# A change to a kernel

A Trainium2 kernel in raw Bass. Each change is traced through the code before it is run; then its result is given, and at the end why.

## The inputs

From the reference program:

~~~python
D_MODEL = 2048
BATCH = 1
SEQ = 256
DEPTH = 1
ATTN_HEAD_DIM = 64
D_ATTN = D_MODEL // 2
N_ATTN_HEADS = D_ATTN // ATTN_HEAD_DIM
ROT_DIM = ATTN_HEAD_DIM // 4
ROPE_THETA = 500000.0
DILATED_PATTERNS = ((128, 1), (512, 4), (2048, 16))
ATTN_BLOCK = 128
SSM_HEAD_DIM = 64
D_SSM = D_MODEL // 2
N_SSM_HEADS = D_SSM // SSM_HEAD_DIM
SSM_GROUPS = 4
SSM_STATE = 128
CONV_WIDTH = 4
SSD_CHUNK = 128
D_CONV = D_SSM + 2 * SSM_GROUPS * SSM_STATE
DT_MIN = 1e-3
DT_MAX = 1e-1
D_MIX = D_ATTN + D_SSM
D_IN = 3 * D_ATTN + D_SSM + D_CONV + N_SSM_HEADS
N_MEM = 256
N_CROSS_HEADS = 4
CROSS_HEAD_DIM = 128
D_CROSS = N_CROSS_HEADS * CROSS_HEAD_DIM
D_FF = 4 * D_MODEL
EPS = 1e-6
D_RNN = D_MODEL
RNN_BLOCKS = 16
RNN_BLOCK = D_RNN // RNN_BLOCKS
RNN_CONV = 4
LRU_C = 8.0
HEAD_DIM = 128
N_HEADS = D_MODEL // HEAD_DIM
N_KV_HEADS = 4
GROUP = N_HEADS // N_KV_HEADS
IDX_HEADS = 16
IDX_DIM = 64
TOPK_MAX = 256
Q_BLOCK = 128
ROPE_FRAC = 4
FFN_CONV = 3
LN_EPS = 1e-5
D_IN_2 = sum(SPLITS)
def setup_inputs(seed=0):
    out = dict(first_inputs(seed))
    for name, value in second_inputs(seed + 1).items():
        if name != "x":
            out[name + "_2"] = value
    return out
def setup_inputs(seed=0):
    import zlib
    import numpy as np
    out = dict(_drawn_inputs(seed))
    spreads = {}
    factors = {'g_cross': 6.183, 'g_mem': 4.419, 'g_cq': 4.916, 'g_ck': 6.498}
    for name, (base, spread) in spreads.items():
        noise = np.random.default_rng([zlib.crc32(name.encode()), seed]).standard_normal(out[name].shape)
        drawn = base * np.exp(spread * noise) if base else spread * noise
        out[name] = jnp.asarray(drawn.astype(out[name].dtype))
    for name, factor in factors.items():
        out[name] = (out[name] * factor).astype(out[name].dtype)
    return out
~~~

## The kernel

This version passes the check below. Parts that the changes do not touch are left out, as marked.

~~~python
from contextlib import ExitStack
import numpy as np
import concourse.bass as bass
from concourse import mybir
F32 = mybir.dt.float32
F32R = mybir.dt.float32r
I32 = mybir.dt.int32
ALU = mybir.AluOpType
ACT = mybir.ActivationFunctionType
AX_X = mybir.AxisListType.X
RAW = 5
RING = 4
# ... lines 13 to 33 left out
def col_layout():
    names = [("conv_w", 64), ("conv_b", 16), ("lru_ba", 16), ("lru_bi", 16), ("ffn_wg", 132), ("ffn_bg", 44),
# ... lines 36 to 38 left out
             ("ln1_b", 16), ("ffn_wu", 132), ("ffn_bu", 44), ("ln2_g", 16), ("ln2_b", 16)]
# ... lines 40 to 59 left out
def granules():
# ... lines 61 to 85 left out
    add("k2", 0, 8)
    add("v2", 0, 8)
    for job, n in (("q2", 4), ("xr", 4), ("gr", 4), ("rnn", 4), ("att", 4), ("w_out2", 4)):
        for c in range(n):
            add(job, c, 8)
    for r, (c0, n) in enumerate(ROUNDS):
        for c in range(c0, c0 + n):
            add("w_gate2", c, 8)
            add("w_lin2", c, 8)
        for c in range(4):
# ... lines 96 to 101 stand in the diff
ON_PE = {"norm_sum", "dt_rows", "dt_sums", "cb_pe", "xs_pe", "ssd_spread", "ssd_y", "ssm_sum",
         "ssm_spread", "qk_sum", "qk_spread", "qk_rot", "sm_qk", "sm_tr", "sm_av", "hn_sum", "hn_spread", "qi_rot",
         "kw_pe", "ix_qk", "lru_pe", "ln_mean", "ln_mrow", "ln_s1", "ln_s2", "ln_rows"}
class Bufs:
    def __init__(self, n, slots, wait):
        self.n, self.wait, self.load, self.booked, self.of, self.over = n, wait, [0] * slots, [], {}, {}
    def span(self, take, give):
        return range(take, max(give + self.wait, take + 1))
    def book(self, key, take, give, step, count):
        for t in self.span(take, give):
            self.load[t] += 1
            assert self.load[t] <= self.n, key
        self.booked.append((take, give, key, step, count))
# ... lines 115 to 121 left out
class Plan:
    def __init__(self):
# ... lines 124 to 137 left out
        for g in range(4, len(self.grans)):
            self.high_at.setdefault(self.slot[new - 1] + 3 if g == new + 3 else self.slot[g - 3], []).append(g)
            early, late = g - new in (2, 3), 4 <= g - new <= 8
            self.low_at.setdefault(self.slot[new - 1] + 3 if early else self.slot[g - 1 if late else g - 2], []).append(g)
        self.chunks = list(self.first)
        self.due, self.latest, self.count_of = {}, {}, {}
        self.T, self.P, self.B = Bufs(NT, self.slots, 1), Bufs(NP, self.slots, 1), Bufs(NB, self.slots, 0)
# ... lines 145 to 153 left out
    def chain(self, t, unit, steps, *bufs, apart=()):
        off = [0]
        for one, two in zip(steps, steps[1:]):
            off.append(off[-1] + (two not in ON_PE or one in ON_PE or two in apart))
        t = max([t] + [self.latest.get(step, 0) - o for step, o in zip(steps, off)])
        at = [(pool, key, off[steps.index(take)], steps.index(give)) for pool, key, take, give in bufs]
# ... lines 160 to 163 left out
        for pool, key, a, i in at:
            pool.book(key, t + a, t + off[i], steps[i], self.count_of[steps[i]])
# ... lines 166 to 176 left out
def norm_steps(P, n, sq):
    acc, add = None, 0
    for u, t in enumerate(sq):
# ... lines 180 to 186 left out
        else:
            was, add = add, max(t, add) + 1
            P.put(f"norm_add{n}", u, add)
            P.T.book(("norm", n, u), t, add, f"norm_add{n}", u)
# ... lines 191 to 193 left out
    end = P.chain(add + 2, n, ("norm_sum", "norm_rs", "norm_spread", "norm_row"),
                  (P.B, ("norm", n), "norm_sum", "norm_row"))
    for s in range(acc, add + 1):
        P.T.load[s] -= 1
    P.T.book(("norm", n, 0), acc, [t for t, x in P.due["norm_sum"].items() if n in x][0], "norm_sum", n + 1)
# ... lines 199 to 201 left out
def head_steps(P, u, t):
# ... lines 203 to 207 left out
    for H in heads(u):
        bufs += [(P.P, ("sm", H), "sm_max", "sm_tr"), (P.T, ("sm", H), "sm_copy", "sm_av"),
                 (P.B, ("sm_qk", H), "sm_qk", "sm_exp" if cross else "sm_max"),
                 (P.B, ("sm_tr", H), "sm_tr", "sm_copy"),
                 (P.B, ("sm_av", H), "sm_av", "co_l" if cross else "sm_out")]
    return P.chain(t, u, steps, *bufs, apart=("sm_tr",) if 4 <= u < 8 else ())
def ln_steps(P, l, job, c0, add, u0):
    e = [P.end(job, c0 + c) for c in range(4)]
    t = P.chain(e[0] + 3, l, ("ln_mean", "ln_mu", "ln_mrow", "ln_shiftrow"),
                (P.B, ("ln_mean", l), "ln_mean", "ln_shiftrow"))
# ... lines 218 to 221 left out
    for u in range(8):
# ... lines 223 to 225 left out
        if 1 <= u < 6:
            acc = max(acc, sq[u]) + 1
            P.put("ln_acc", (l, u), acc)
            P.T.book(("ln_sq", l, u), sq[u], acc, "ln_acc", 6 * l + u)
            if u == 1:
                one = acc
    P.put("ln_acc", (l, 6), acc + 1)
    s1 = max(acc + 3, e[3] - 1)
    late = max(s1 + 1, sq[7] + 1)
    P.put("ln_s1", l, s1)
    P.T.book(("ln_x", l), one, s1, "ln_s1", l + 1)
    P.T.book(("ln_sq", l, 0), sq[0], s1, "ln_s1", l + 1)
    for u in (6, 7):
        P.T.book(("ln_sq", l, u), sq[u], late, "ln_s2", l + 1)
# ... lines 240 to 245 stand in the diff
        P.put("ln_y", (l, u), t)
        if l == 0:
            P.put("ln_hi", u, t + 1)
            P.put("ln_lo", u, t + 1)
        P.put("ln_fin", (l, u), end)
        P.T.book(("ln_y", l, u), t, end, "ln_fin", 8 * l + u + 1)
def make_plan():
    P = Plan()
    E, T, B = P.end, P.T, P.B
    for f in range(8, 16, 2):
# ... lines 256 to 263 left out
    acs = P.chain(E("dt") + 1, 0, ("dt_copy", "dt_rows", "dt_x", "dt_exp", "dt_one", "dt_ln", "dt_end", "dt_sums",
                                   "dt_acs"),
                  (T, ("dt",), "dt_copy", "dt_rows"), (B, ("dt_rows",), "dt_rows", "dt_x"),
                  (B, ("dt_sums",), "dt_sums", "dt_acs"))
# ... lines 268 to 274 left out
    for j in range(8):
        t = E("qkqk"[j // 2], j // 4) + 1 + j % 2
        rope.append(P.chain(t, j, ("qk_scale", "qk_sq", "qk_sum", "qk_rs", "qk_wide", "qk_spread", "qk_gain", "qk_rot",
                                   "qk_rope"),
                            (T, ("qk", j), "qk_sq", "qk_rope"), (B, ("qk", j), "qk_sum", "qk_rope")))
# ... lines 280 to 282 left out
    for g in range(4):
        P.chain(conv + 1 + g, g, ("cb_pe", "cb_mask"), (B, ("cb", g), "cb_pe", "cb_mask"))
        xs = P.chain(max(acs, conv + 1) + g, g, ("xs_pe", "xs_mul"), (B, ("xs", g), "xs_pe", "xs_mul"))
    t = max(xs + 1, z0 + 1)
    for u in range(8):
        t = max(t, (z0, z0 + 1, z - 1, z)[u // 2] + 1)
        bufs = [(B, ("ssd_spread", u), "ssd_spread", "ssd_exp"), (T, ("ssd", u), "ssd_out", "ssd_out")]
        for h in (2 * u, 2 * u + 1):
            bufs += [(P.P, ("ssd", h), "ssd_exp", "ssd_y"), (B, ("ssd_y", h), "ssd_y", "ssd_out")]
        t = P.chain(t, u, ("ssd_spread", "ssd_exp", "ssd_mask", "ssd_y", "ssd_out"), *bufs) - 1
        if u % 2:
            ssm = P.chain(t + 4, u // 2, ("ssm_sq", "ssm_sum", "ssm_rs", "ssm_spread", "ssm_gain"),
                          (T, ("ssm", u // 2), "ssm_sq", "ssm_sum"), (B, ("ssm", u // 2), "ssm_sum", "ssm_gain"))
# ... lines 296 to 318 left out
    for u in range(4):
        P.chain(E(("w_ck", "w_cq")[u // 2]) + 1 + u % 2, u,
                ("hn_scale", "hn_sq", "hn_sum", "hn_rs", "hn_spread", "hn_gain"),
                (T, ("hn", u), "hn_sq", "hn_sum"), (B, ("hn", u), "hn_sum", "hn_gain"))
# ... lines 323 to 342 left out
    for u in range(4):
        qi = P.chain(E("qi", u // 2) + 1 + u % 2, u, ("qi_copy", "qi_rot", "qi_rope"),
                     (T, ("qi", u), "qi_rope", "qi_rope"), (B, ("qi", u), "qi_rot", "qi_rope"))
    P.chain(E("kiwi") + 1, 0, ("kw_copy", "kw_pe", "kw_wi", "kw_ki"), (T, ("kw",), "kw_copy", "kw_ki"),
            (B, ("kw_dup",), "kw_pe", "kw_ki"), (B, ("kw_tr",), "kw_pe", "kw_wi"))
    for u in range(8):
        bufs = []
        for h in (2 * u, 2 * u + 1):
            bufs += [(T, ("ix", h), "ix_relu", "ix_acc"), (B, ("ix", h), "ix_qk", "ix_relu")]
# ... lines 352 to 362 left out
    for u in range(8):
        t = E("gr", u // 2) + 1 + u % 2
        P.chain(t, u, ("gr_sq", "gr_poly", "gr_tanh", "gr_gelu"))
        T.book(("gr", u), t, t + 3 + GELU_WAIT[u], "gr_mul", u + 1)
# ... lines 367 to 372 left out
    for u in range(8):
        t = P.chain(E("xr", u // 2) + 1 + u % 2, u, ("xr_tap", "xr_taps"))
        steps = ("lru_pe", "lru_tanh", "lru_la", "lru_exp", "lru_m", "lru_sqrt", "lru_scan")
        t = P.chain(t + 2, u, steps, (B, ("lru", 2 * u), "lru_pe", "lru_tanh"), (B, ("lru", 2 * u + 1), "lru_pe", "lru_tanh"),
# ... lines 377 to 388 left out
        P.chain(max([s for s, x in P.due["at_mul"].items() if u in x][0], P.slot[P.first["att", 3] + u]) + 1, u,
                ("mg_hi", "mg_lo"))
    ln_steps(P, 0, "w_out2", 0, "add2", 0)
    for c in range(11):
        for b in range(2):
# ... lines 394 to 397 left out
            T.book(("gt", u), t, s + 2, "mu_mul", u + 1)
# ... lines 399 to 401 left out
    for bufs in (P.T, P.P, P.B):
        bufs.settle()
    return P
class Signals:
    def __init__(self, nc, ctx, plan):
        self.nc, self.ctx, self.plan, self.sems = nc, ctx, plan, {}
    def __getitem__(self, step):
        while step in SHARED:
            step = SHARED[step]
        if step not in self.sems:
            self.sems[step] = self.ctx.enter_context(self.nc.semaphore("s_" + step))
# ... lines 413 to 422 left out
    def wait_ge(self, sem, value):
        if self.seen.get(sem.name, 0) < value:
            self.seen[sem.name] = value
            self.e.wait_ge(sem, value)
# ... lines 427 to 435 left out
def two(x):
    return x.rearrange("p (a t) -> p a t", a=2)
def flat(x):
    return x.rearrange("p a t -> p (a t)")
def twice(x):
    return x.unsqueeze(1).to_broadcast([128, 2, 256])
def f32(x):
    return x.bitcast(F32)
def program(nc, A):
    CL, CN = cst_layout()
    VL, VN = col_layout()
    P = make_plan()
    ctx = ExitStack()
    with ctx:
# ... lines 450 to 455 left out
        stat = sb("stat", [128, 24])
        xT = sb("xT", [128, 16, 256])
# ... lines 458 to 461 left out
        rb = sb("rb", [128, 4, 256])
# ... lines 463 to 511 left out
        def V(name, i=0, n=1):
            a, _ = VL[name]
            return cols[:, a + i:a + i + n]
        def pair(x, u):
            return flat(x[:, 2 * u:2 * u + 2, :])
        def bank(job, c, b):
            return ps[2 * (P.chunks.index((job, c)) % 2) + b]
        def T(*key):
            return Ts[P.T.of[key]]
        def S(*key):
            return ps[4 + P.B.of[key]]
# ... lines 523 to 530 left out
        def free_S(on, *key):
            if P.B.over[key]:
                on.wait_ge(*s(*P.B.over[key]))
# ... lines 534 to 595 left out
        def sync(e):
# ... lines 597 to 601 left out
            for f in range(0, 16, 2):
                e.dma_start(xT[:, f:f + 2, :], A["xT"][:, f:f + 2, :]).then_inc(s[f"x{f // 2}"], 16)
# ... lines 604 to 612 left out
            for t in range(P.slots):
# ... lines 614 to 633 left out
                for l, u in P("ln_fin", t):
                    if l == 1:
                        on.wait_ge(*s("ln_fin", 8 + u + 1))
                        e.dma_start(A["out"][:, 2 * u:2 * u + 2, :], xT[:, 2 * u:2 * u + 2, :]).then_inc(s["out"], 16)
            on.wait_ge(s["out"], 128)
        def tensor(e):
# ... lines 640 to 644 left out
            def spread(out, col):
                return tr(out, col.to_broadcast([128, 128]))
# ... lines 647 to 726 left out
            def gran(g):
                job, c, k, n = P.grans[g]
                q = P.chunks.index((job, c))
# ... lines 730 to 769 left out
            def norm_sum(n):
                on.wait_ge(*s(f"norm_add{n}", NORM_PAIRS[n]))
                free_S(on, "norm", n)
                token_sums(S("norm", n), 0, T("norm", n, 0), 1, True).then_inc(s["norm_sum"], 1)
            def norm_spread(n):
                on.wait_ge(*s("norm_rs", n + 1))
                for k in range(2):
                    m = spread(S("norm", n)[:, 128 * k:128 * k + 128], rcol[:, 2 * n + k:2 * n + k + 1])
                m.then_inc(s["norm_spread"], 1)
            def dt_rows(_):
                on.wait_ge(*s("dt_copy", 1))
                free_S(on, "dt_rows")
# ... lines 782 to 784 left out
            def dt_sums(_):
                out, dta = S("dt_sums"), dts[:, 4, :]
                on.wait_ge(*s("dt_end", 1))
                free_S(on, "dt_sums")
# ... lines 789 to 791 left out
            def xs_pe(g):
                out = S("xs", g)
                on.wait_ge(*s("xbc_silu", g + 1))
                free_S(on, "xs", g)
# ... lines 796 to 800 left out
            def cb_pe(g):
                out = S("cb", g)
                on.wait_ge(*s("xbc_silu", 7 + g // 2))
                free_S(on, "cb", g)
                mm(out[:, 0:256], xbc[:, 8 + g, 0:128], xbc[:, 12 + g, :])
                mm(out[:, 256:384], xbc[:, 8 + g, 128:256], xbc[:, 12 + g, 128:256]).then_inc(s["cb_pe"], 1)
            def ssd_spread(u):
                out, acs = S("ssd_spread", u), dts[:, 5, :]
                on.wait_ge(*s("dt_acs", 1))
                free_S(on, "ssd_spread", u)
                for i in range(2):
                    for t in range(2):
                        a, h = 256 * i + 128 * t, 2 * u + i
                        m = spread(out[:, a:a + 128], acs[:, 16 * t + h:16 * t + h + 1])
                m.then_inc(s["ssd_spread"], 1)
            def ssd_y(u):
# ... lines 817 to 819 left out
                for h in two_heads:
                    free_S(on, "ssd_y", h)
# ... lines 822 to 826 left out
            def ssm_sum(g):
                on.wait_ge(*s("ssm_sq", g + 1))
                free_S(on, "ssm", g)
                token_sums(S("ssm", g), 0, T("ssm", g), 2, True).then_inc(s["ssm_sum"], 1)
            def ssm_spread(g):
                on.wait_ge(*s("ssm_rs", g + 1))
                for k in range(2):
                    m = spread(S("ssm", g)[:, 128 * k:128 * k + 128], root(1 + g)[:, k:k + 1])
                m.then_inc(s["ssm_spread"], 1)
            def qk_sum(j):
                out, sq = S("qk", j), T("qk", j)
                on.wait_ge(*s("qk_sq", j + 1))
                free_S(on, "qk", j)
# ... lines 840 to 855 left out
            def sm_qk(u):
# ... lines 857 to 862 left out
                for H in heads(u):
                    free_S(on, "sm_qk", H)
# ... lines 865 to 869 left out
            def sm_tr(u):
                on.wait_ge(*s("sm_norm", u + 1))
                for H in heads(u):
                    out, p, blocks, pos = S("sm_tr", H), Pt("sm", H), head(H)[3], 0
                    free_S(on, "sm_tr", H)
# ... lines 875 to 881 left out
            def sm_av(u):
# ... lines 883 to 889 left out
                for H in heads(u):
                    free_S(on, "sm_av", H)
# ... lines 892 to 897 left out
            def hn_sum(u):
                sq = T("hn", u)
                on.wait_ge(*s("hn_sq", u + 1))
                free_S(on, "hn", u)
# ... lines 902 to 904 left out
            def hn_spread(u):
                on.wait_ge(*s("hn_rs", u + 1))
                for n in range(4):
                    m = spread(S("hn", u)[:, n * 128:n * 128 + 128], root(5 + u)[:, n:n + 1])
                m.then_inc(s["hn_spread"], 1)
            def qi_rot(u):
                on.wait_ge(*s("qi_copy", u + 1))
                free_S(on, "qi", u)
                mm(S("qi", u)[:, :], C("rot64"), pair(qi, u)).then_inc(s["qi_rot"], 1)
            def kw_pe(_):
                kw, out, to = T("kw"), S("kw_dup"), S("kw_tr")
                on.wait_ge(*s("kw_copy", 1))
                free_S(on, "kw_dup")
                mm(out[:, 0:256], C("dup")[0:64, :], kw[0:64, 0:256])
                mm(out[:, 256:512], C("rotdup")[0:64, :], kw[0:64, 0:256])
                free_S(on, "kw_tr")
# ... lines 921 to 923 left out
            def ix_qk(u):
# ... lines 925 to 927 left out
                for h in two_heads:
                    free_S(on, "ix", h)
# ... lines 930 to 935 left out
            def lru_pe(u):
                for n in (2 * u, 2 * u + 1):
# ... lines 938 to 940 left out
                    free_S(on, "lru", n)
                    mm(out[:, 0:256], lw[:, n % 4, 0, :], xr[:, n, :])
                    mm(out[:, 256:512], lw[:, n % 4, 1, :], xr[:, n, :]).then_inc(s["lru_pe"], 1)
            def ln_mean(l):
                on.wait_ge(*(s("add2", 2) if l == 0 else s("add3", 18)))
                free_S(on, "ln_mean", l)
                token_sums(S("ln_mean", l), 0, flat(xT[:, 0:4, :]), 4, True).then_inc(s["ln_mean"], 1)
            def ln_mrow(l):
                on.wait_ge(*s("ln_mu", l + 1))
                for k in range(2):
                    m = spread(S("ln_mean", l)[:, 128 * k:128 * k + 128], stat[:, k:k + 1])
                m.then_inc(s["ln_mrow"], 1)
            def ln_s1(l):
                out = S("ln_s", l)
                on.wait_ge(*s("ln_acc", 6 * l + 6))
                free_S(on, "ln_s", l)
                token_sums(out, 0, T("ln_x", l), 1, True)
                token_sums(out, 2, T("ln_sq", l, 0), 1, False).then_inc(s["ln_s1"], 1)
            def ln_s2(l):
                out = S("ln_s", l)
                for u in (6, 7):
                    on.wait_ge(*(s("add2", u + 1) if l == 0 else s("add3", 17 + u)))
                    token_sums(out, 0, pair(xT, u), 2, False)
                for u in (6, 7):
                    on.wait_ge(*s("ln_sq", 8 * l + u + 1))
                    m = token_sums(out, 2, T("ln_sq", l, u), 2, False)
                m.then_inc(s["ln_s2"], 1)
                keep_busy(l, 4)
            def keep_busy(l, n):
                a, out = CL["ident"][0], bank(*(("w_down2", 10) if l else ("w_gate2", 0)), 0)
                for _ in range(n):
                    mm(out[:, 0:256], C("ones"), cst[:, a:a + 256])
            def ln_rows(l):
                on.wait_ge(*s("ln_stat", l + 1))
# ... lines 975 to 981 stand in the diff
                    gran(P.at[t])
                if t == 0:
                    on.wait_ge(s["cst"], 16)
                for u in P("ln_rows", t):
                    ln_rows(u)
                for u in P("ln_s2", t):
                    ln_s2(u)
                for u in P("ln_s1", t):
                    ln_s1(u)
                for u in P("ln_mrow", t):
# ... lines 992 to 1038 left out
        def scalar(e):
            on = Waits(e)
            own = Tick(s["act"])
            def fn(out, x, func, **kw):
                return e.activation(out, x, func, **kw)
            def high(g):
# ... lines 1045 to 1047 left out
                fn(spots(WH, g), pieces(g), ACT.Copy).then_inc(s["hi"], 1)
            def gain_high(oh, to, src, gain, f):
                return fn(oh[:, to, :], src[:, f, :], ACT.Copy, scale=V(gain, f))
            def x_hi(f):
                on.wait_ge(s[f"x{f // 2}"], 16)
                for n in (f, f + 1):
                    gain_high(XH, n, xT, "g_mix", n).then_inc(s["x_hi"], 1)
            def norm_sq(n, u):
                x = (xT, qT, memT, xT, xT)[n]
# ... lines 1057 to 1068 left out
            def norm_row(n):
                on.wait_ge(*s("norm_spread", n + 1))
                fn(rb[:, NORM_ROW[n], :], S("norm", n)[:, 0:256], ACT.Copy).then_inc(s["norm_row"], 1)
            def xbc_tap(u):
# ... lines 1073 to 1075 left out
                for k in range(2):
                    f = 2 * u + k
                    m = fn(xbc[:, f, :], b[:, 256 * k:256 * k + 256], ACT.Identity, scale=V("conv_w", 48 + f),
                           bias=V("conv_b", f))
# ... lines 1080 to 1083 left out
            def dt_copy(_):
                free_T(on, "dt")
                on.wait_ge(s["gemm"], P.count("dt"))
                fn(T("dt")[0:16, 0:256], bank("dt", 0, 0)[0:16, 0:256], ACT.Copy).then_inc(s["dt_copy"], 1)
            def dt_exp(_):
                fn(dts[:, 6, 0:16], V("a_log", 0, 16), ACT.Exp)
# ... lines 1090 to 1094 left out
            def z_tanh(u):
                free_T(on, "z", u)
                on.wait_ge(*s("z_scale", u + 1))
                fn(T("z", u)[:, :], pair(zT, u), ACT.Tanh, scale=0.5).then_inc(s["z_tanh"], 1)
            def ssd_exp(u):
                y, acs = S("ssd_spread", u), dts[:, 5, :]
                on.wait_ge(*s("ssd_spread", u + 1))
                for h in (2 * u, 2 * u + 1):
                    p, a = Pt("ssd", h), 256 * (h % 2)
                    free_P(on, "ssd", h)
                    fn(p[:, 0:256], y[:, a:a + 256], ACT.Relu, scale=-1.0, bias=acs[:, h:h + 1])
                    m = fn(p[:, 256:384], y[:, a + 128:a + 256], ACT.Relu, scale=-1.0, bias=acs[:, 16 + h:17 + h])
                m.then_inc(*own.up())
                on.wait_ge(*own.now)
                for h in (2 * u, 2 * u + 1):
                    p = Pt("ssd", h)
                    m = fn(p[:, 0:384], p[:, 0:384], ACT.Exp, scale=-1.0)
# ... lines 1112 to 1116 left out
            def ms_hi(u):
                on.wait_ge(*s("ssm_gain", 4))
                fn(MH[:, 2 * u:2 * u + 2, :], zT[:, 2 * u:2 * u + 2, :], ACT.Copy).then_inc(s["ms_hi"], 1)
# ... lines 1120 to 1129 left out
            def qk_wide(j):
                on.wait_ge(*s("qk_rs", j + 1))
                fn(T("qk", j)[:, :].rearrange("p (c d) -> p c d", d=64),
                   root(5 + j % 4)[:, 0:8].unsqueeze(2).to_broadcast([128, 8, 64]), ACT.Copy).then_inc(s["qk_wide"], 1)
            def v_copy(u):
                c, t = u // 2, u % 2
                on.wait_ge(s["gemm"], P.count("v", c))
                fn(vR[:, t, c * 512:c * 512 + 512], bank("v", c, t)[:, :], ACT.Copy,
                   scale=rcol[:, t:t + 1]).then_inc(s["v_copy"], 1)
            def sm_exp(u):
                _, bias, sums, _ = sm_root(u)
                on.wait_ge(*s("sm_max", u + 1))
                for i, H in enumerate(heads(u)):
                    p = Pt("sm", H)
                    x = S("sm_qk", H) if 16 <= H < 20 else p
                    for t, (a, b) in enumerate(spans(H)):
                        c = 2 * i + t
                        m = fn(p[:, a:b], x[:, a:b], ACT.Exp, bias=bias[:, c:c + 1], scale=head_scale(H),
                               accum_out=sums[:, c:c + 1])
                m.then_inc(s["sm_exp"], 1)
            def sm_copy(u):
                on.wait_ge(*s("sm_tr", u + 1))
                for H in heads(u):
                    w = 128 * sum(head(H)[3])
                    free_T(on, "sm", H)
                    m = fn(T("sm", H)[:, 0:w], S("sm_tr", H)[:, 0:w], ACT.Copy)
                m.then_inc(s["sm_copy"], 1)
            def sm_out(u):
# ... lines 1158 to 1160 left out
                for H in heads(u):
                    m = fn(AH2[:, H - 16, :] if 16 <= H < 20 else head(H)[0], head_out(H), ACT.Copy)
# ... lines 1163 to 1168 left out
            def ca_hi(u):
                on.wait_ge(s["gemm"], P.count("v", 1) if u < 4 else P.count("w_out_a", 3))
                on.wait_ge(*s("adda", u + 1))
                gain_high(XH, (2 * u + 8) % 16, xT, "g_cross", 2 * u)
                gain_high(XH, (2 * u + 9) % 16, xT, "g_cross", 2 * u + 1).then_inc(s["ca_hi"], 1)
# ... lines 1174 to 1182 left out
            def cv_copy(t):
                on.wait_ge(s["gemm"], P.count("w_cv"))
                fn(cv[:, t, :], bank("w_cv", 0, t)[:, :], ACT.Copy, scale=rcol[:, 4 + t:5 + t]).then_inc(s["cv_copy"], 1)
            def ml_hi(u):
                on.wait_ge(*s("addc", u + 1))
                gain_high(XH, 2 * u, xT, "g_mlp", 2 * u)
                gain_high(XH, 2 * u + 1, xT, "g_mlp", 2 * u + 1).then_inc(s["ml_hi"], 1)
# ... lines 1190 to 1193 left out
            def up_hi(u):
# ... lines 1195 to 1197 left out
                fn(AH2[:, f:f + 2, :], two(T("up", u)), ACT.Copy).then_inc(s["up_hi"], 1)
            def x3_hi(u):
                on.wait_ge(s["gemm"], P.count("w_up", 15))
                on.wait_ge(*s("dn", 25 + u))
                fn(XH[:, 2 * u:2 * u + 2, :], xT[:, 2 * u:2 * u + 2, :], ACT.Copy).then_inc(s["x3_hi"], 1)
# ... lines 1203 to 1208 left out
            def qi_copy(u):
                on.wait_ge(s["gemm"], P.count("qi", u // 2))
                fn(pair(qi, u), bank("qi", u // 2, u % 2)[:, :], ACT.Copy).then_inc(s["qi_copy"], 1)
            def kw_copy(_):
                free_T(on, "kw")
                on.wait_ge(s["gemm"], P.count("kiwi"))
                fn(T("kw")[0:80, 0:256], bank("kiwi", 0, 0)[0:80, 0:256], ACT.Copy).then_inc(s["kw_copy"], 1)
            def kw_wi(_):
                on.wait_ge(*s("kw_pe", 1))
                x = S("kw_tr")[:, 0:160].rearrange("p (a n) -> p a n", a=2)[:, :, 64:80]
                fn(wi[:, :].rearrange("p (a n) -> p a n", a=2), x, ACT.Copy, scale=0.25).then_inc(s["kw_wi"], 1)
            def ix_relu(u):
                on.wait_ge(*s("ix_qk", u + 1))
                for h in (2 * u, 2 * u + 1):
                    free_T(on, "ix", h)
                    m = fn(T("ix", h)[:, 0:384], S("ix", h)[:, 0:384], ACT.Relu, scale=0.125)
                m.then_inc(s["ix_relu"], 1)
            def v2_copy(t):
                on.wait_ge(s["gemm"], P.count("v2"))
                fn(v2[:, t, :], bank("v2", 0, t)[:, :], ACT.Copy).then_inc(s["v2_copy"], 1)
            def xr_tap(u):
                b = bank("xr", u // 2, u % 2)
                on.wait_ge(s["gemm"], P.count("xr", u // 2))
                for k in range(2):
                    f = 2 * u + k
                    m = fn(xr[:, f, :], b[:, 256 * k:256 * k + 256], ACT.Identity, scale=V("rnn_w", 48 + f),
                           bias=V("rnn_b", f))
                m.then_inc(s["xr_tap"], 1)
            def lru_tanh(u):
                for n in (2 * u, 2 * u + 1):
# ... lines 1239 to 1241 left out
                    fn(y[:, 0:256], x[:, 0:256], ACT.Tanh, scale=0.5, bias=V("lru_ba", n))
                    m = fn(y[:, 256:512], x[:, 256:512], ACT.Tanh, scale=0.5, bias=V("lru_bi", n))
                m.then_inc(s["lru_tanh"], 1)
            def lru_exp(u):
# ... lines 1246 to 1249 left out
                for n in (2 * u, 2 * u + 1):
                    a, y = T("lru_g", n), T("lru_y", n)
                    fn(a[:, 0:256], y[:, 0:256], ACT.Exp, scale=2.0)
                    m = fn(y[:, 0:256], y[:, 0:256], ACT.Exp)
                m.then_inc(s["lru_exp"], 1)
            def lru_sqrt(u):
                on.wait_ge(*s("lru_m", u + 1))
                for n in (2 * u, 2 * u + 1):
                    y = T("lru_y", n)
                    m = fn(y[:, 256:512], y[:, 256:512], ACT.Sqrt, scale=-0.25)
# ... lines 1260 to 1264 left out
            def gr_tanh(u):
                b = T("gr", u)
                on.wait_ge(*s("gr_poly", u + 1))
                fn(b[:, :], b[:, :], ACT.Tanh, scale=float(np.sqrt(2.0 / np.pi))).then_inc(s["gr_tanh"], 1)
            def rn_tanh(u):
                free_T(on, "rn", u)
                on.wait_ge(s["gemm"], P.count("rnn", u // 2))
                fn(T("rn", u)[:, :], bank("rnn", u // 2, u % 2)[:, :], ACT.Tanh, scale=0.5).then_inc(s["rn_tanh"], 1)
            def at_tanh(u):
                free_T(on, "at", u)
                on.wait_ge(s["gemm"], P.count("att", u // 2))
                fn(T("at", u)[:, :], bank("att", u // 2, u % 2)[:, :], ACT.Tanh, scale=0.5).then_inc(s["at_tanh"], 1)
            def mg_hi(u):
                on.wait_ge(s["gemm"], P.first["att", 3] + u + 1)
                on.wait_ge(*s("at_mul", u + 1))
                fn(XH[:, 2 * u:2 * u + 2, :], xr[:, 2 * u:2 * u + 2, :], ACT.Copy, scale=0.5).then_inc(s["mg_hi"], 1)
            def ln_shiftrow(l):
                on.wait_ge(*s("ln_mrow", l + 1))
                fn(rb[:, 2, :], S("ln_mean", l)[:, 0:256], ACT.Copy).then_inc(s["ln_shiftrow"], 1)
            def ln_sq(l, u):
                free_T(on, "ln_sq", l, u)
                on.wait_ge(*(s("add2", u + 1) if l == 0 else s("add3", 17 + u)))
                on.wait_ge(*s("ln_shift", 8 * l + u + 1))
                fn(T("ln_sq", l, u)[:, :], pair(xT, u), ACT.Square).then_inc(s["ln_sq"], 1)
            def ln_hi(u):
                y = T("ln_y", 0, u)
                on.wait_ge(s["gemm"], P.count("w_out2", 3))
                for n in range(2):
                    f = 2 * u + n
                    on.wait_ge(*s("ln_y", f + 1))
# ... lines 1295 to 1300 stand in the diff
                    f = 2 * u + n
                    on.wait_ge(*s("ln_y", 16 * l + f + 1))
                    m = fn(xT[:, f, :], y[:, 256 * n:256 * n + 256], ACT.Identity, bias=V(("ln1_b", "ln2_b")[l], f))
                m.then_inc(s["ln_fin"], 1)
            def gt_tap(u):
                x, y = bank("w_gate2", u // 2, u % 2), T("gt", u)
                free_T(on, "gt", u)
                on.wait_ge(s["gemm"], P.count("w_gate2", u // 2))
                for k in range(2):
                    f = 2 * u + k
                    m = fn(y[:, 256 * k:256 * k + 256], x[:, 256 * k:256 * k + 256], ACT.Identity,
                           scale=V("ffn_wg", 88 + f), bias=V("ffn_bg", f))
# ... lines 1313 to 1317 left out
            def mu_tap(u):
# ... lines 1319 to 1321 left out
                for k in range(2):
                    f = 2 * u + k
                    m = fn(y[:, 256 * k:256 * k + 256], x[:, 256 * k:256 * k + 256], ACT.Identity,
                           scale=V("ffn_wu", 88 + f), bias=V("ffn_bu", f))
                m.then_inc(s["mu_tap"], 1)
            def mu_hi(u):
# ... lines 1328 to 1332 left out
                fn(AH4[:, f:f + 2, :], two(T("mu", u)), ACT.Copy).then_inc(s["mu_hi"], 1)
# ... lines 1334 to 1337 left out
            for t in range(P.slots):
# ... lines 1339 to 1344 left out
                for l, u in P("ln_fin", t):
                    ln_fin(l, u)
# ... lines 1347 to 1447 left out
        def gpsimd(e):
# ... lines 1449 to 1460 left out
                m.then_inc(s[f"norm_add{n}"], 1)
            def ln_acc(l, u):
                x, q = T("ln_x", l), T("ln_sq", l, 0)
                if u > 1:
                    on.wait_ge(*s("ln_acc", 6 * l + u - 1))
                if u == 6:
                    add(x[:, 0:256], x[:, 0:256], x[:, 256:512])
                    add(q[:, 0:256], q[:, 0:256], q[:, 256:512]).then_inc(s["ln_acc"], 1)
                    return
                on.wait_ge(*s("ln_sq", 8 * l + u + 1))
                if u == 1:
# ... lines 1472 to 1483 stand in the diff
            def tt(out, a, b, op):
                return e.tensor_tensor(out, a, b, op)
            def ts(out, a, s1, s2, op0, op1=None):
                if op1 is None:
                    return e.tensor_scalar(out, a, s1, None, op0)
                return e.tensor_scalar(out, a, s1, s2, op0, op1)
            def stt(out, a, x, b, op0, op1):
                return e.scalar_tensor_tensor(out=out, in0=a, scalar=x, in1=b, op0=op0, op1=op1)
            def low(g):
                on.wait_ge(s["hi"], g + 1)
                tt(spots(WL, g), pieces(g), f32(spots(WH, g)), ALU.subtract).then_inc(s["lo"], 1)
            def gain_low(oh, ol, to, src, gain, f):
                return stt(ol[:, to, :], src[:, f, :], V(gain, f), f32(oh[:, to, :]), ALU.mult, ALU.subtract)
            def pair_low(oh, ol, f, src):
                return tt(ol[:, f:f + 2, :], src, f32(oh[:, f:f + 2, :]), ALU.subtract)
            def x_lo(f):
                for n in (f, f + 1):
                    on.wait_ge(s["x_hi"], n + 1)
                    gain_low(XH, XL, n, xT, "g_mix", n).then_inc(s["x_lo"], 1)
# ... lines 1503 to 1506 left out
            def rsqrt(out, src, n, scale, eps):
                v, q = root(0)[:, 0:n], root(0)[:, 8:8 + n]
                ts(v, src, scale, eps, ALU.mult, ALU.add).then_inc(*own.up())
# ... lines 1510 to 1547 left out
            def xbc_scale(u):
# ... lines 1549 to 1551 left out
                tt(two(T("xbc", u)), two(bank("xbc", u // 2, u % 2)), twice(rb[:, 0, :]), ALU.mult).then_inc(s["xbc_scale"], 1)
            def xbc_taps(u):
                on.wait_ge(*s("xbc_tap", u + 1))
                taps = [[V("conv_w", w * 16 + 2 * u + k) for w in range(4)] for k in range(2)]
# ... lines 1556 to 1573 left out
            def dt_x(_):
# ... lines 1575 to 1577 left out
                for t in range(2):
                    m = stt(x[:, 16 * t:16 * t + 16], S("dt_rows")[:, 16 * t:16 * t + 16], rcol[:, t:t + 1],
                            V("dt_bias", 0, 16), ALU.mult, ALU.add)
# ... lines 1581 to 1612 left out
            def z_scale(u):
                on.wait_ge(s["gemm"], P.count("z", u // 2))
                tt(zT[:, 2 * u:2 * u + 2, :], two(bank("z", u // 2, u % 2)), twice(rb[:, 0, :]), ALU.mult).then_inc(
# ... lines 1616 to 1626 left out
            def ssd_out(u):
# ... lines 1628 to 1630 left out
                for h in (2 * u, 2 * u + 1):
                    o = slice(64 * (h % 2), 64 * (h % 2) + 64)
                    stt(b[o, :], xbc[o, u, :], V("d_skip", u)[o, :], S("ssd_y", h)[o, 0:256], ALU.mult,
# ... lines 1634 to 1640 left out
            def ssm_gain(g):
                on.wait_ge(*s("ssm_spread", g + 1))
                for f in (2 * g, 2 * g + 1):
                    m = stt(zT[:, f, :], zT[:, f, :], V("g_ssm_out", f), S("ssm", g)[:, 0:256], ALU.mult, ALU.mult)
# ... lines 1645 to 1681 left out
            def qk_scale(j):
                x, p = qk_of(j)
                on.wait_ge(s["gemm"], P.count("qk"[j // 2 % 2], j // 4))
                tt(x[:, 2 * p:2 * p + 2, :], two(bank("qk"[j // 2 % 2], j // 4, j % 2)), twice(rb[:, 0, :]),
# ... lines 1686 to 1689 left out
            def qk_gain(j):
                x = pair(*qk_of(j))
                on.wait_ge(*s("qk_spread", j + 1))
                stt(x, x, V(("g_q", "g_k")[j // 2 % 2]), S("qk", j)[:, :], ALU.mult, ALU.mult).then_inc(s["qk_gain"], 1)
            def rotate(x, p, b, turned, cos, sin):
                x = x[:, 2 * p:2 * p + 2, :]
                tt(two(b), two(turned), twice(sin), ALU.mult)
                tt(x, x, twice(cos), ALU.mult).then_inc(*own.up())
                on.wait_ge(*own.now)
                return tt(x, x, two(b), ALU.add)
# ... lines 1700 to 1705 left out
            def sm_max(u):
                most, bias, _, _ = sm_root(u)
# ... lines 1708 to 1722 left out
                ts(bias, most, -head_scale(H), None, ALU.mult).then_inc(s["sm_max"], 1)
# ... lines 1724 to 1741 left out
            def adds(u):
                on.wait_ge(s["gemm"], P.count("w_out_s", u // 2))
                tt(pair(xT, u), pair(xT, u), bank("w_out_s", u // 2, u % 2)[:, :], ALU.add).then_inc(s["adds"], 1)
            def add_scaled(u, b, x, row):
                tt(two(b), two(x), twice(row), ALU.mult).then_inc(*own.up())
                on.wait_ge(*own.now)
                return tt(pair(xT, u), pair(xT, u), b[:, :], ALU.add)
            def adda(u):
# ... lines 1750 to 1752 left out
                add_scaled(u, T("adda", u), bank("w_out_a", u // 2, u % 2), rb[:, 1, :]).then_inc(s["adda"], 1)
            def ca_lo(u):
                on.wait_ge(*s("ca_hi", u + 1))
                gain_low(XH, XL, (2 * u + 8) % 16, xT, "g_cross", 2 * u)
                gain_low(XH, XL, (2 * u + 9) % 16, xT, "g_cross", 2 * u + 1).then_inc(s["ca_lo"], 1)
# ... lines 1758 to 1761 left out
            def hn_scale(u):
# ... lines 1763 to 1766 left out
                tt(x[:, 2 * p:2 * p + 2, :], two(bank(job, 0, p)), twice(rb[:, n, :]), ALU.mult).then_inc(s["hn_scale"], 1)
# ... lines 1768 to 1770 left out
            def hn_gain(u):
                x = pair((ck, cq)[u // 2], u % 2)
                on.wait_ge(*s("hn_spread", u + 1))
                stt(x, x, V(("g_ck", "g_cq")[u // 2]), S("hn", u)[:, :], ALU.mult, ALU.mult).then_inc(s["hn_gain"], 1)
            def addc(u):
                on.wait_ge(s["gemm"], P.count("w_co", u // 2))
                tt(pair(xT, u), pair(xT, u), bank("w_co", u // 2, u % 2)[:, :], ALU.add).then_inc(s["addc"], 1)
            def ml_lo(u):
                on.wait_ge(*s("ml_hi", u + 1))
                gain_low(XH, XL, 2 * u, xT, "g_mlp", 2 * u)
                gain_low(XH, XL, 2 * u + 1, xT, "g_mlp", 2 * u + 1).then_inc(s["ml_lo"], 1)
# ... lines 1782 to 1785 left out
            def up_lo(u):
                on.wait_ge(*s("up_hi", u + 1))
                pair_low(AH2, AL2, 2 * (u % 8), two(T("up", u))).then_inc(s["up_lo"], 1)
            def dn(u):
# ... lines 1790 to 1792 left out
                add_scaled(u % 8, T("dn", u), bank("w_down", u // 2, u % 2), rb[:, 0, :]).then_inc(s["dn"], 1)
            def x3_lo(u):
                on.wait_ge(*s("x3_hi", u + 1))
                pair_low(XH, XL, 2 * u, xT[:, 2 * u:2 * u + 2, :]).then_inc(s["x3_lo"], 1)
            def lam_x(_):
                on.wait_ge(*s("mem_lo", 8))
                ts(sps[:, 0, :], V("lru_lam", 0, 16), -1.0, None, ALU.mult).then_inc(*own.up())
# ... lines 1800 to 1825 left out
            rows = ((0, 128), (128, 384))
            def ix_acc(u):
# ... lines 1828 to 1831 left out
                for h in (2 * u, 2 * u + 1):
                    if h % 2:
                        on.wait_ge(*own.now)
                    for t, (a, b) in enumerate(rows):
# ... lines 1836 to 1846 left out
            def tk_round(i):
                on.wait_ge(*(s("tk_round", i) if i else s("tk_start", 1)))
                for t, (a, b) in enumerate(rows):
# ... lines 1850 to 1852 left out
                for t, (a, b) in enumerate(rows):
# ... lines 1854 to 1862 left out
            def rq(u):
                x, p, job, c = (k2, u, "k2", 0) if u < 2 else (q2, u - 2, "q2", u // 2 - 1)
                y, b, to = two(bank(job, c, u % 2)), two(T("rq", u)), x[:, 2 * p:2 * p + 2, :]
# ... lines 1866 to 1870 left out
                tt(to, y, twice(tab[:, 0, :]), ALU.mult).then_inc(*own.up())
                on.wait_ge(*own.now)
                tt(to[0:64, :, :], to[0:64, :, :], b[0:64, :, :], ALU.add).then_inc(s["rq"], 1)
            def xr_taps(u):
                on.wait_ge(*s("xr_tap", u + 1))
                taps = [[V("rnn_w", w * 16 + 2 * u + k) for w in range(4)] for k in range(2)]
# ... lines 1877 to 1933 left out
            def ln_mu(l):
                on.wait_ge(*s("ln_mean", l + 1))
                ts(stat[:, 0:2], S("ln_mean", l)[:, 0:2], 1.0 / 512, None, ALU.mult).then_inc(s["ln_mu"], 1)
            def ln_shift(l, u):
                x = xT[:, 2 * u:2 * u + 2, :]
                on.wait_ge(*s("ln_shiftrow", l + 1))
                if u < 2 or l == 1:
                    m = tt(x, x, twice(rb[:, 2, :]), ALU.subtract)
                else:
                    m = stt(x, x, ALPHA, twice(rb[:, 2, :]), ALU.mult, ALU.subtract)
                m.then_inc(s["ln_shift"], 1)
            def add2(u):
                x, b = pair(xT, u), bank("w_out2", u // 2, u % 2)[:, :]
# ... lines 1947 to 1953 left out
            def ln_stat(l):
                x = S("ln_s", l)
                d, v, rs, m, q = (stat[:, 4 + 2 * n:6 + 2 * n] for n in range(5))
                on.wait_ge(*s("ln_s2", l + 1))
                ts(q, x[:, 0:2], 1.0 / 2048, None, ALU.mult).then_inc(*own.up())
                ts(d, x[:, 0:2], -1.0 / 2048, None, ALU.mult).then_inc(*own.up())
                ts(m, x[:, 2:4], 1.0 / 2048, LN_EPS, ALU.mult, ALU.add).then_inc(*own.up())
                on.wait_ge(*own.now)
                for k in range(2):
                    stt(v[:, k:k + 1], d[:, k:k + 1], q[:, k:k + 1], m[:, k:k + 1], ALU.mult, ALU.add).then_inc(*own.up())
                root_of(rs, v, q).then_inc(*own.up())
                on.wait_ge(*own.now)
                tt(m, d, rs, ALU.mult).then_inc(s["ln_stat"], 1)
            def ln_y(l, u):
# ... lines 1968 to 1973 stand in the diff
                    stt(y[n], xT[:, f, :], V(g, f), rows[:, 0:256], ALU.mult, ALU.mult).then_inc(*own.up())
                    done.append(own.now)
                for n in range(2):
                    f = 2 * u + n
                    on.wait_ge(*done[n])
                    stt(y[n], rows[:, 256:512], V(g, f), y[n], ALU.mult, ALU.add).then_inc(s["ln_y"], 1)
            def ln_lo(u):
                y = halves_of(T("ln_y", 0, u))
                for n in range(2):
                    f = 2 * u + n
                    on.wait_ge(*s("ln_hi", f + 1))
                    m = stt(XL[:, f, :], y[n], V("ln1_b", f), f32(XH[:, f, :]), ALU.add, ALU.subtract)
                m.then_inc(s["ln_lo"], 1)
            def gt_taps(u):
                on.wait_ge(*s("gt_tap", u + 1))
                taps = [[V("ffn_wg", w * 44 + 2 * u + k) for w in range(3)] for k in range(2)]
# ... lines 1990 to 1994 left out
            def mu_taps(u):
                on.wait_ge(*s("mu_tap", u + 1))
                taps = [[V("ffn_wu", w * 44 + 2 * u + k) for w in range(3)] for k in range(2)]
# ... lines 1998 to 2003 left out
            def mu_lo(u):
                on.wait_ge(*s("mu_hi", u + 1))
                pair_low(AH4, AL4, 2 * (u - 2 * ROUNDS[u // 8][0]), two(T("mu", u))).then_inc(s["mu_lo"], 1)
            def add3(u):
                x, b = pair(xT, u % 8), bank("w_down2", u // 2, u % 2)[:, :]
                on.wait_ge(s["gemm"], P.count("w_down2", u // 2))
                if u < 8:
                    on.wait_ge(*s("ln_fin", u + 1))
# ... lines 2012 to 2021 left out
            for t in range(P.slots):
# ... lines 2023 to 2028 left out
                for l, u in P("ln_y", t):
                    ln_y(l, u)
# ... lines 2031 to 2237 left out
def kernel(**inputs):
# ... lines 2239 to 2241 left out
    I = {k: np.asarray(v) for k, v in inputs.items()}
# ... lines 2243 to 2255 left out
    parts = {
# ... lines 2257 to 2264 left out
        "ffn_bg": col(fb[0:5632]), "ffn_bu": col(fb[5632:]), "ln2_g": col(I["ln2_g_2"]), "ln2_b": col(I["ln2_b_2"]),
    }
    VL, _ = col_layout()
# ... lines 2268 to 2273 left out
    arrays = {
        "xT": feat(I["x"][0]), "memT": feat(I["mem"][0]), "pos": np.ascontiguousarray(I["positions"]),
# ... lines 2276 to 2294 left out
~~~

## The check

Each version is built for the chip and then run in the instruction-level simulator with its race detector on. The run must end, and the outputs must be finite and agree with the reference within bounds. A version can fail by a data race, a semaphore race, a deadlock, NaN or inf, wrong values, a read of memory that it has not written, or a refusal by the build. The simulator fills memory that was never written with NaN and refuses most reads of bytes that still belong to an earlier tile.

## Change 1, to the kernel above

~~~diff
--- before.py
+++ after.py
@@ -96,6 +96,7 @@
             add("w_down2", 4 * r + c, 2 * n)
     return out
 KIWI = ((0, 12), (12, 4))
+LAST_ON_POOL = (1, 3, 5)
 PAUSE = {("w_co", 0, 0): 9, ("w_co", 0, 1): 1, ("w_gate2", 0, 0): 7}
 TAIL = 18
 GELU_WAIT = (4, 4, 2, 2, 0, 0, 0, 0)
@@ -240,6 +241,8 @@
     for i, step in enumerate(("ln_s2", "ln_stat", "ln_rows")):
         P.put(step, l, late + i)
     P.B.book(("ln_s", l), s1, late + 10, "ln_y", 16 * l + 16)
+    if l:
+        P.B.book(("ln_mean2",), late + 2, late + 5, "ln_fin", 9)
     for u in range(8):
         t = late + 3 + u
         end = t + 1 if l else t + 3
@@ -975,7 +978,12 @@
                 for n, c in enumerate((8, 9, 10, 11)):
                     m = spread(S("ln_s", l)[:, 128 * n:128 * n + 128], stat[:, c:c + 1])
                 m.then_inc(s["ln_rows"], 1)
-                if l == 0:
+                if l:
+                    free_S(on, "ln_mean2")
+                    for k in range(2):
+                        m = spread(S("ln_mean2")[:, 128 * k:128 * k + 128], stat[:, 10 + k:11 + k])
+                    m.then_inc(s["ln_meanrow_pe"], 1)
+                else:
                     keep_busy(l, 3)
             for t in range(P.slots):
                 if t in P.at:
@@ -1295,6 +1303,16 @@
                     fn(XH[:, f, :], y[:, 256 * n:256 * n + 256], ACT.Identity, bias=V("ln1_b", f)).then_inc(s["ln_hi"], 1)
             def ln_fin(l, u):
                 y = T("ln_y", l, u)
+                if l and u == 0:
+                    on.wait_ge(s["ln_meanrow_pe"], 1)
+                    fn(rb[:, 3, :], S("ln_mean2")[:, 0:256], ACT.Copy).then_inc(s["ln_meanrow"], 1)
+                if l and u in LAST_ON_POOL:
+                    on.wait_ge(s["ln_sub"], LAST_ON_POOL.index(u) + 1)
+                    for n in range(2):
+                        f = 2 * u + n
+                        m = fn(xT[:, f, :], y[:, 256 * n:256 * n + 256], ACT.Identity, scale=V("ln2_g", f), bias=V("ln2_b", f))
+                    m.then_inc(s["ln_fin"], 1)
+                    return
                 if l == 0:
                     on.wait_ge(*s("ln_lo", u + 1))
                 for n in range(2):
@@ -1472,12 +1490,20 @@
                     free_T(on, "ln_x", l)
                 add(x[:, :], pair(xT, 0) if u == 1 else x[:, :], pair(xT, u))
                 add(q[:, :], q[:, :], T("ln_sq", l, u)[:, :]).then_inc(s["ln_acc"], 1)
+            def ln_sub(u):
+                y = two(T("ln_y", 1, u))
+                on.wait_ge(s["ln_meanrow"], 1)
+                on.wait_ge(*s("ln_y", 16 + 2 * u + 2))
+                e.tensor_tensor(y, y, twice(rb[:, 3, :]), ALU.add).then_inc(s["ln_sub"], 1)
             for t in range(P.slots):
                 for n in range(5):
                     for u in P(f"norm_add{n}", t):
                         norm_add(n, u)
                 for l, u in P("ln_acc", t):
                     ln_acc(l, u)
+                for l, u in P("ln_y", t):
+                    if l and u in LAST_ON_POOL:
+                        ln_sub(u)
         def vector(e):
             on = Waits(e)
             own = Tick(s["dve"])
@@ -1968,6 +1994,9 @@
                 g, rows, y = ("ln1_g", "ln2_g")[l], S("ln_s", l), halves_of(T("ln_y", l, u))
                 free_T(on, "ln_y", l, u)
                 on.wait_ge(*s("ln_rows", l + 1))
+                if l and u in LAST_ON_POOL:
+                    tt(two(T("ln_y", l, u)), xT[:, 2 * u:2 * u + 2, :], twice(rows[:, 0:256]), ALU.mult).then_inc(s["ln_y"], 2)
+                    return
                 done = []
                 for n in range(2):
                     f = 2 * u + n
~~~

### Trace

1. Hunks in diff order.
 - `LAST_ON_POOL = (1, 3, 5)`: new module constant.
 - `ln_steps`: for l = 1, books PSUM key `("ln_mean2",)` in pool B over `late + 2` to `late + 5`, released by `ln_fin` 9.
 - PE `ln_rows(1)`: two extra spreads of `stat[:, 10:12]` into the new bank, semaphore `ln_meanrow_pe`. `keep_busy(l, 3)` stays for l = 0.
 - ACT `ln_fin`: at (1, 0) copies that bank to `rb[:, 3, :]` and signals `ln_meanrow`. For (1, 1), (1, 3), (1, 5) it waits on `ln_sub` and writes xT with scale `ln2_g` and bias `ln2_b`.
 - Pool: new `ln_sub` adds `rb[:, 3, :]` in place to the `ln_y` tile, signals `ln_sub`.
 - DVE `ln_y`: for those three units, one multiply with `ln_y` incremented by 2.

2. Arithmetic. `d, v, rs, m, q` unpack to `stat` columns 4:6, 6:8, 8:10, 10:12, 12:14. `ln_rows` spreads columns 8, 9, 10, 11, so `rows[:, 0:256]` is rs for 256 tokens and `rows[:, 256:512]` is m. With `d = -sum/2048` and `tt(m, d, rs, ALU.mult)`, m is -mean·rs. The old path gave x·g·rs + m·g, then + b in `ln_fin`. The new one gives x·rs on DVE, + m on Pool, ·g + b on ACT. `stat[:, 10 + k:11 + k]` for k = 0, 1 is columns 10 and 11, which is m for token halves 0 and 1, landing in columns 0:128 and 128:256. The sign is already negative, so `ALU.add` is right despite the name `ln_sub`. The values agree.

3. Feature indexing. For u = 3, f = 6 and 7; the tile's halves 0:256 and 256:512 are features 6 and 7, because `two` splits p (a t) with a = 2 and the input is `xT[:, 6:8, :]`. ACT uses `V("ln2_g", f)` and `V("ln2_b", f)`, both in `col_layout` with 16 columns. The gain is per partition and the row per token, as each op assumes. `gt_tap` already gives ACT Identity a pointer scale and pointer bias together, and the Trainium skill's ScalarE page allows both as [128, 1] operands.

4. PSUM bank. Does the booking cover the accesses? Pool B has wait 0, so the span is `range(late + 2, late + 5)`: slots late+2, +3, +4. The PE writes at late+2 (`ln_rows` is i = 2). ACT reads in `ln_fin(1, 0)`, with t = late + 3 and end = late + 4. Both lie inside. The release is `ln_fin` count 9: eight increments from l = 0, then (1, 0). The ACT copy precedes that increment on the same engine. `free_S(on, "ln_mean2")` looks up `("ln_mean2",)`, the booked key, and stands before the first write. The bank therefore belongs only to this key, which closes the bank-collision question. Capacity: of the printed l = 1 bookings, `ln_s` spans these slots and `ln_mean` ends at `ln_shiftrow`, before them; the assert in `book` guards the rest. `settle` is left out.

5. PE operands. `spread` is the transpose used for the other rows in `ln_rows`; `stat` columns 10 and 11 are written by the final `tt` of `ln_stat`, whose increment `ln_rows` waits for through `s("ln_stat", l + 1)`. The first group's `m.then_inc(s["ln_rows"], 1)` is attached before `m` is rebound, so both signals ride on their own last transpose. The Trainium skill's TensorE page says matmuls complete in program order, so the k = 1 increment covers k = 0 too.

6. `rb[:, 3, :]`. Is the row still read by someone? `rb` has four rows; printed readers are row 0 (xbc, z, qk, dn), row 1 (adda), row 2 (`ln_shift`), and `rb[:, n, :]` in `hn_scale`. All but `ln_shift` belong to the first block. Their results feed xT through `adds`, `adda`, `addc` and `dn` long before. The ACT write waits on `ln_meanrow_pe`, which follows `ln_stat` on DVE, which follows those DVE reads in one in-order queue. The write therefore comes after every printed reader. `NORM_ROW` is left out. The new reader, Pool, waits `s["ln_meanrow"]` at 1, written only by that copy.

7. `ln_y` counts. Entering l = 1 the count is 16. u = 0: 17, 18. u = 1: +2 gives 20. u = 2: 21, 22. u = 3: 24. u = 5: 28. u = 7: 31, 32. `ln_sub(u)` waits 16 + 2u + 2: 20, 24, 28, exactly the counts after the three multiplies. Even units wait `16 * l + f + 1`, for u = 2 at f = 4: 21. The `ln_s` release at 32 still holds. All increments are DVE's, in queue order, so no other increment can stand in. Is an increment of 2 legal on a compute instruction? The Trainium skill's overview lists compute semaphores as incrementing by 1, as against 16 for DMA; it names no refusal of a larger step, and the builder's code is not printed. This stays a small open risk.

8. Data order for u = 1. DVE reads `xT[:, 2:4]` and writes the tile after `free_T`; Pool waits 20, reads and rewrites the tile; ACT waits `ln_sub` ≥ 1, reads the tile and writes xT; `ln_fin` becomes 10; the out DMA waits 8 + 1 + 1 = 10. The xT read before ACT's overwrite is ordered through Pool. `LAST_ON_POOL.index(u) + 1` gives 1, 2, 3 for 1, 3, 5, matching Pool's issue order by slot. `m` carries `ln_fin` from the second half only; both halves are on ACT's FIFO. The early `return` skips the ordinary wait, which `ln_sub` replaces.

9. Tile reuse. The `ln_y` tile is released by `ln_fin` 8l + u + 1, and ACT raises that only after Pool is done, so the added stage is inside the tenancy even though end stays t + 1.

10. Deadlock. ACT at (1, 0) waits for PE's `ln_rows`, which needs DVE's `ln_stat` and an older bank release. Pool at u = 1 waits ACT's copy, issued before ACT waits for anything of u = 1, and DVE's count 20. DVE may wait for a tile held by an earlier unit, whose ACT and Pool work needs only earlier DVE counts. Every edge points to earlier work. All of Pool's `ln_acc(1, ·)` lies in slots before `ln_s1`, ahead of `ln_sub`.

11. Engine rules. Pool touches only the SBUF tile and `rb`, never PSUM. DVE's multiply has one PSUM input. Pool's in-place add keeps each core on its own partitions, so the Trainium skill's warning about cross-core Pool reads does not bite. Neighbouring DVE instructions write other tiles. New names `two`, `twice`, `S`, `T`, `rb`, `tt` are all in scope. Three more semaphores are created by `Signals`; the total cannot be formed from printed lines.

12. Weighing. No certain fault was found. The riskiest new access is Pool's rewrite of the tile between DVE and ACT, closed by `on.wait_ge(*s("ln_y", 16 + 2 * u + 2))` and `on.wait_ge(s["ln_sub"], LAST_ON_POOL.index(u) + 1)`. The remaining doubts are the increment of 2, the semaphore total, and the unprinted `NORM_ROW`. The expectation is that the version passes.

Verdict before the run: it passes the check (chance of passing: 85 in 100).

### Result

The version passed the check. It also gave the right result on a Trainium2 chip.

## Why change 1 passed

A near version failed with a data race:

~~~text
PsumBankConflict: PSUM bank conflict (core 0): Activation READ(ps5) and the earlier DVE READ(ps5) both use PSUM bank 5, partitions 0-31, and nothing orders them: the earlier instruction is DVE instruction #2584 and engine Activation is only synchronized with DVE instructions through #2582.
[cut]
~~~

From that version to this one:

~~~diff
--- before.py
+++ after.py
@@ -242,4 +242,6 @@
         P.put(step, l, late + i)
     P.B.book(("ln_s", l), s1, late + 10, "ln_y", 16 * l + 16)
+    if l:
+        P.B.book(("ln_mean2",), late + 2, late + 5, "ln_fin", 9)
     for u in range(8):
         t = late + 3 + u
@@ -977,5 +979,10 @@
                     m = spread(S("ln_s", l)[:, 128 * n:128 * n + 128], stat[:, c:c + 1])
                 m.then_inc(s["ln_rows"], 1)
-                if l == 0:
+                if l:
+                    free_S(on, "ln_mean2")
+                    for k in range(2):
+                        m = spread(S("ln_mean2")[:, 128 * k:128 * k + 128], stat[:, 10 + k:11 + k])
+                    m.then_inc(s["ln_meanrow_pe"], 1)
+                else:
                     keep_busy(l, 3)
             for t in range(P.slots):
@@ -1298,6 +1305,6 @@
                 y = T("ln_y", l, u)
                 if l and u == 0:
-                    on.wait_ge(*s("ln_rows", 2))
-                    fn(rb[:, 3, :], S("ln_s", 1)[:, 256:512], ACT.Copy).then_inc(s["ln_meanrow"], 1)
+                    on.wait_ge(s["ln_meanrow_pe"], 1)
+                    fn(rb[:, 3, :], S("ln_mean2")[:, 0:256], ACT.Copy).then_inc(s["ln_meanrow"], 1)
                 if l and u in LAST_ON_POOL:
                     on.wait_ge(s["ln_sub"], LAST_ON_POOL.index(u) + 1)
~~~

The likeliest break is PSUM: ACT needs the row of -mean·rs while DVE is still in `ln_y(1, u)`, which reads `S("ln_s", l)`. In the near version ACT copied `S("ln_s", 1)[:, 256:512]` after waiting for `ln_rows` alone. That orders ACT after PE, but not against DVE's reads of the same bank. The message reports two reads of `ps5`, by Activation and DVE, with Activation synchronized through #2582 and the DVE read being #2584. It names no source lines; the pair is likely that copy and a `stt` of `ln_y`.

The rule is on the Trainium skill's PSUM page: two engines on one bank and quadrant collide, ScalarE reads against VectorE reads included. The message states the same for bank 5, partitions 0-31.

Here ACT reads `S("ln_mean2")[:, 0:256]`, a bank booked for slots late+2 to late+4 under its own key. PE writes it after `free_S(on, "ln_mean2")`, ACT reads it after `ln_meanrow_pe`, and the bank goes on only at `ln_fin` 9, past the copy. No printed DVE line touches it.

The trace in hindsight. Step 4 decided it: the key, the slots and release 9 are right, and "belongs only to this key" is the reason the collision cannot occur. It did not name the rival, DVE's reads of `ln_s` beside ACT's copy, and step 12 ranked Pool's tile rewrite as the riskiest access instead.

The results settle the open doubts for this program: the increment of 2 on `ln_y`, the three added semaphores, bank capacity and the placement by the left-out `settle` were accepted, and the chip gave the right result. Step 6 rested partly on the left-out `NORM_ROW`; the check reported no race on `rb[:, 3, :]`.

To carry over. When a change gives ScalarE a copy of a PSUM row that VectorE is also reading, check that the two reads are in different banks or ordered by a semaphore; a wait on the TensorE producer alone does not order the two readers.
